# A change to a kernel

A Trainium2 kernel in Tile for eight cores. Each change is traced through the code before it is run; then its result is given, and at the end why.

## The inputs

From the reference program:

~~~python
D_MODEL = 1024
BATCH = 1
SEQ = 2048
DEPTH = 1
CHUNK = 64
MIX_WIDTH = D_MODEL
POOL_WIDTH = MIX_WIDTH // 2
POOL_WINDOWS = (2, 4, 8, 16)
POOL_GROUPS = len(POOL_WINDOWS)
POOL_GROUP_DIM = POOL_WIDTH // POOL_GROUPS
DN_WIDTH = MIX_WIDTH - POOL_WIDTH
DN_HEADS = 4
DN_HEAD_DIM = DN_WIDTH // DN_HEADS
CONV_K = 4
IN_COLS = POOL_WIDTH + 4 * DN_WIDTH + 2 * DN_HEADS
MEM_LEN = 256
XA_HEADS = 4
XA_HEAD_DIM = D_MODEL // XA_HEADS
D_FF = 4 * D_MODEL
EPS = 1e-6
kernel_name = "hymba_pool_gdn_memxattn_layer"
_drawn_inputs = setup_float32
def setup_float32(seed: int = 0) -> dict:
    key = jax.random.key(0)
    ks = jax.random.split(key, 24)
    def nrm(k, shape, scale):
        return jax.random.normal(k, shape, jnp.float32) * scale
    def gain(k, shape):
        return 1.0 + 0.05 * jax.random.normal(k, shape, jnp.float32)
    L = DEPTH
    return {
        "x": nrm(ks[0], (BATCH, SEQ, D_MODEL), 1.0),
        "mem": nrm(ks[1], (BATCH, MEM_LEN, D_MODEL), 1.0),
        "norm_mix_g": gain(ks[2], (L, D_MODEL)),
        "w_in": nrm(ks[3], (L, D_MODEL, IN_COLS), D_MODEL ** -0.5),
        "w_pool": nrm(ks[4], (L, POOL_GROUPS, POOL_GROUP_DIM, POOL_GROUP_DIM), POOL_GROUP_DIM ** -0.5),
        "pool_scale": gain(ks[5], (L, POOL_WIDTH)),
        "conv_w": nrm(ks[6], (L, CONV_K, 3 * DN_WIDTH), CONV_K ** -0.5),
        "a_log": jnp.log(jax.random.uniform(ks[7], (L, DN_HEADS), jnp.float32, 1.0, 16.0)),
        "dt_bias": 0.5 + 0.1 * jax.random.normal(ks[8], (L, DN_HEADS), jnp.float32),
        "dn_out_norm_g": gain(ks[9], (L, DN_HEAD_DIM)),
        "w_out": nrm(ks[10], (L, MIX_WIDTH, D_MODEL), MIX_WIDTH ** -0.5),
        "norm_xattn_g": gain(ks[11], (L, D_MODEL)),
        "mem_norm_g": gain(ks[12], (L, D_MODEL)),
        "w_xq": nrm(ks[13], (L, D_MODEL, D_MODEL), D_MODEL ** -0.5),
        "w_xk": nrm(ks[14], (L, D_MODEL, D_MODEL), D_MODEL ** -0.5),
        "w_xv": nrm(ks[15], (L, D_MODEL, D_MODEL), D_MODEL ** -0.5),
        "w_xo": nrm(ks[16], (L, D_MODEL, D_MODEL), D_MODEL ** -0.5),
        "norm_mlp_g": gain(ks[17], (L, D_MODEL)),
        "w_up": nrm(ks[18], (L, D_MODEL, D_FF), D_MODEL ** -0.5),
        "w_down": nrm(ks[19], (L, D_FF, D_MODEL), D_FF ** -0.5),
        "final_norm_g": gain(ks[20], (D_MODEL,)),
    }
def setup_float32(seed=0):
    import zlib
    import numpy as np
    out = dict(_drawn_inputs(seed))
    spreads = {}
    factors = {'dt_bias': 8.0,
     'dn_out_norm_g': 3.243,
     'norm_xattn_g': 8.0,
     'mem_norm_g': 8.0,
     'norm_mlp_g': 6.526}
    for name, (base, spread) in spreads.items():
        noise = np.random.default_rng([zlib.crc32(name.encode()), seed]).standard_normal(out[name].shape)
        drawn = base * np.exp(spread * noise) if base else spread * noise
        out[name] = __import__('jax').numpy.asarray(drawn.astype(out[name].dtype))
    for name, factor in factors.items():
        out[name] = (out[name] * factor).astype(out[name].dtype)
    return out
def setup_inputs():
    return {k: jnp.asarray(v).astype(jnp.bfloat16) for k, v in setup_float32(0).items()}
~~~

## The kernel

This version passes the check below. Parts that the changes do not touch are left out, as marked.

~~~python
import math
from collections import deque
from contextlib import ExitStack
import concourse.bass as bass
from concourse import mybir
from concourse.libnrt import PhysicalAddress, get_dma_mask_from_physical, logical_to_physical_core_id
AF = mybir.ActivationFunctionType
ALU = mybir.AluOpType
AX = mybir.AxisListType
BF = mybir.dt.bfloat16
F32 = mybir.dt.float32
HF = mybir.dt.float16
P = 128
NCORES = 8
ROWS = 256
HALO = 16
D = 1024
EPS = 1e-6
# ... lines 19 to 39 left out
class Kernel:
# ... lines 41 to 48 left out
    def ps(self, shape, dtype=F32, tag="mm", bufs=None):
        return self.pp.tile(shape, dtype, tag=tag, name=tag, bufs=bufs or (6 if tag == "mm" else 2))
    def copy(self, out, in_, eng=None):
        if eng is None:
            self.rr ^= 1
            eng = "v" if self.rr else "s"
        if eng == "v":
# ... lines 56 to 58 left out
    def rstd_from(self, out, ss, scale, eps_tile, bias=0.0):
        n = ss.shape[0]
        t = self.np.tile([P, ss.shape[1]], F32, name="lnt", tag="lnt%d" % ss.shape[1])
        self.act(t[:n], ss, AF.Ln, bias=eps_tile[:n], scale=scale)
        self.act(out, t[:n], AF.Exp, scale=-0.5)
    def silu_exp(self, x, shape):
        e = self.sp.tile(shape, F32, name="esig", tag="esig", bufs=2)
        self.act(e[:], x, AF.Exp, scale=-1.0)
        self.act(e[:], e[:], AF.Ln, bias=1.0)
# ... lines 68 to 122 left out
    def bcast_load(self, name, n, pool=None, eng=None):
# ... lines 124 to 126 left out
        (eng or self.nc.gpsimd).dma_start(t[:], src.to_broadcast([P, n]))
        return t
    def load_inputs(self):
        nc, ins = self.nc, self.ins
        x = ins["x"]
        self.xt = self.ap.tile([P, 2, D], BF, name="xt")
        self.xh = self.ap.tile([HALO, D], BF, name="xh", tag="zs")
# ... lines 134 to 137 left out
        hs = ((self.pid_s + 7) % 8) * ROWS + (ROWS - HALO)
        rows = lambda i: nc.sync.dma_start(self.xt[:, i, :], x[0, bass.ds(self.pid_s * ROWS + i * P, P), :])
        rows(0)
        nc.sync.dma_start(self.xh[:], x[0, bass.ds(hs, HALO), :])
        rows(1)
        self.w_k = self.load_w("w_in", 1024, 512)
        nc.sync.dma_start(self.w_ba[:], ins["w_in"][0][:, 2560:2568].rearrange("(k p) n -> p k n", p=P))
        self.dtb = self.bcast_load("dt_bias", 4, eng=nc.sync)
        self.alog = self.bcast_load("a_log", 4, eng=nc.sync)
# ... lines 147 to 150 left out
        self.mem = self.ap.tile([P, 2, D], BF, name="mem", tag="mA")
# ... lines 152 to 160 left out
        self.g_xa = self.ap.tile([P, D], BF, name="g_xa")
        nc.sync.dma_start(self.g_xa[:], ins["norm_xattn_g"][0:1, :].to_broadcast([P, D]))
        self.w_pool = self.cp.tile([P, 4, P], BF, name="w_pool")
        nc.sync.dma_start(self.w_pool[:], ins["w_pool"][0].rearrange("g c d -> c g d"))
    def consts(self):
# ... lines 166 to 168 left out
        self.eps = f("eps", [P, 1], F32)
# ... lines 170 to 175 left out
        vec.memset(self.eps[:], EPS)
# ... lines 177 to 184 left out
        vec.tensor_scalar(self.notfirst[:], self.oh[:, 0:1], -1.0, 1.0, ALU.mult, ALU.add)
        cwh = f("cwh", [56, P], HF)
        self.rc = f("rc", [P, HALO], F32)
        vec.tensor_copy(cwh[:], self.cw[:])
        def select(name, dt, op, pattern, base, mult, src=None):
# ... lines 190 to 194 left out
        self.pw = cp.tile([P, HALO], F32, name="pw")
        pool.iota(self.pw[:], pattern=[[1, HALO]], base=1, channel_multiplier=0,
# ... lines 197 to 199 left out
        self.m_str = select("m_str", HF, ALU.is_gt, [[1, P]], 0, -1)
        self.m1 = f("m1", [P, P], HF)
        pool.memset(self.m1[:], 0.0)
        v = self.m1[:].rearrange("p (m s) -> p m s", s=2)
        o = self.onesb[:].rearrange("p (m s) -> p m s", s=2)
        pool.affine_select(out=v[:, :, 1:2], in_=o[:, :, 1:2], compare_op=ALU.is_equal, fill=0.0,
                           base=0, pattern=[[-2, 64], [0, 1]], channel_multiplier=1)
        self.negb, self.mlev = negb, {}
        for b in LEVELS:
            self.mlev[b] = f("mlev%d" % b, [P, 64], HF)
        for b in LEVELS:
            self.level_mask(b)
        pt = self.ps([P, 56], HF, tag="tp")
        nc.tensor.transpose(pt[:], cwh[:], self.ident[:56, :56])
        self.cwT = f("cwT", [P, 56], F32)
        vec.tensor_copy(self.cwT[:], pt[:])
        vec.reciprocal(self.rc[:], self.pw[:])
        self.diag = self.ap.tile([P, 8, 4, P], HF, name="diag", tag="big")
        self.diag_q = self.ap.tile([P, 4, 4, P], HF, name="diag_q")
        self.m_inc = cp.tile([P, P], HF, name="m_inc")
        pool.affine_select(out=self.m_inc[:], in_=self.onesb[:], compare_op=ALU.is_ge, fill=0.0,
                           base=0, pattern=[[1, P]], channel_multiplier=-1)
    def level_mask(self, b):
        m = 64 // b
        v = self.mlev[b][:].rearrange("p (m e) -> p m e", e=b)
        o = self.negb[:, 0:64].rearrange("p (m e) -> p m e", e=b)
        sel = self.nc.gpsimd.affine_select
        sel(out=v, in_=o, compare_op=ALU.is_ge, fill=0.0, base=-b, pattern=[[-2 * b, m], [0, b]], channel_multiplier=1)
        sel(out=v, in_=v, compare_op=ALU.is_ge, fill=0.0, base=2 * b - 1, pattern=[[2 * b, m], [0, b]],
            channel_multiplier=-1)
    def taps(self, t, j):
        return self.diag_q[:, t, j, :] if t < 4 else self.diag[:, t - 4, j, :]
    def make_diag(self, t, eng=None):
        for j in range(4):
            c = j * 12 + t
            if eng is self.nc.scalar:
                eng.activation(self.taps(t, j), self.ident[:], AF.Copy, scale=self.cwT[:, c:c + 1])
            else:
                (eng or self.nc.gpsimd).tensor_scalar(self.taps(t, j), self.ident[:], self.cwT[:, c:c + 1], None,
                                                      ALU.mult)
    def late_consts(self):
        nc, cp = self.nc, self.cp
        self.cnt = cp.tile([P, 4, HALO], F32, name="cnt")
        for g, w in enumerate((2, 4, 8, 16)):
            t = cp.tile([P, HALO], F32, name="cn%d" % g)
            nc.gpsimd.tensor_scalar(t[:], self.rc[:], 1.0 / w, -1.0 / w, ALU.max, ALU.add)
            nc.gpsimd.tensor_scalar(self.cnt[:, g, :], t[:], self.oh[:, 0:1], 1.0 / w, ALU.mult, ALU.add)
    def late_gains(self):
        nc, cp = self.nc, self.cp
        gh = cp.tile([13, P], HF, name="gh")
        nc.vector.tensor_copy(gh[:], self.gains[:])
        return gh
    def gains_T(self, gh):
        nc = self.nc
        pt = self.ps([P, 13], HF, tag="tp")
        nc.tensor.transpose(pt[:], gh[:], self.ident[:13, :13])
        gT = self.cp.tile([P, 13], F32, name="gT")
        self.gmT, self.psT, self.goT = gT[:, 0:8], gT[:, 8:12], gT[:, 12:13]
        return lambda: nc.vector.tensor_copy(gT[:], pt[:])
    def sumsq(self, src, n=P, eng="s", cols=D):
        nc = self.nc
        ss = self.np.tile([P, 1], F32, name="ss", tag="ss", bufs=6)
        junk = self.np.tile([P, D], BF, name="junk", tag="junk" + eng, bufs=1)
        if eng == "s":
            nc.scalar.activation(junk[:n, :cols], src, AF.Square, accum_out=ss[:n])
        else:
            nc.vector.tensor_tensor_reduce(out=junk[:n, :cols], in0=src, in1=src, scale=1.0, scalar=0.0,
                                           op0=ALU.mult, op1=ALU.add, accum_out=ss[:n])
        return ss
    def transposes(self, src, n=P, cut=4, tag="tp"):
        pts = [self.ps([P, hi - lo, n], HF, tag=tag) for lo, hi in ((0, cut), (cut, 8))]
        for k in range(8):
            out = pts[0][:, k, :] if k < cut else pts[1][:, k - cut, :]
            self.nc.tensor.transpose(out, src[:n, k * P:(k + 1) * P], self.ident[:n, :n])
        return pts
    def norm_in(self):
        nc, npool = self.nc, self.np
        self.hT = hT = self.ap.tile([P, 8, HALO + ROWS], HF, name="hT")
        x0, x1 = self.xt[:, 0, :], self.xt[:, 1, :]
        small = lambda: npool.tile([P, 1], F32, name="rs", tag="rs", bufs=8)
# ... lines 280 to 311 stand in the diff
        for _ in range(n):
            self.nc.tensor.matmul(t[:, 0:P], lhsT=self.onesb[:], rhs=self.onesb[:], start=True, stop=True)
    def gain_copy(self, out, pts, gT):
        nc = self.nc
        for k in range(3):
            nc.scalar.activation(out[:, k, :], pts[0][:, k, :], AF.Copy, scale=gT[:, k:k + 1])
        nc.vector.tensor_tensor(out[:, 3:8, :], pts[1][:], bc(gT[:, 3:8], [P, 5, P]), ALU.mult)
    def proj_ba(self):
        nc, hT = self.nc, self.hT
        pb = self.ps([P, 2, 8])
        for i in range(2):
            for k in range(8):
                nc.tensor.matmul(pb[:, i, :], lhsT=hT[:, k, HALO + i * P:HALO + (i + 1) * P], rhs=self.w_ba[:, k, :],
                                 start=(k == 0), stop=(k == 7))
        self.ba = self.ap.tile([P, 2, 8], F32, name="ba")
        nc.vector.tensor_copy(self.ba[:], pb[:])
    def fill(self, n=1):
        for _ in range(n):
            if self.pend:
                self.pend()
                self.pend = None
            if self.units:
                pe, self.pend = self.units.popleft()
                pe()
    def flush(self):
        while self.units or self.pend:
            self.fill()
    def unit(self, pe, ev=None):
        self.units.append((pe, ev))
    def proj_mm(self, w, h, halo=4):
        pr = self.ps([P, halo + ROWS])
        for k in range(8):
# ... lines 344 to 349 stand in the diff
            for j in range(4):
                self.nc.tensor.matmul(pc[:, u, :], lhsT=self.taps(t0 + hp * 2 + u, j),
                                      rhs=raw[:, u, 1 + j:1 + j + ROWS], start=(j == 0), stop=(j == 3))
        return pc
    def raw_tile(self):
        return self.sp.tile([P, 2, 4 + ROWS], HF, name="raw", tag="raw", bufs=4)
    def proj_units(self, name):
        w, t0 = {"q": (self.w_q, 0), "v": (self.w_v, 8)}[name]
        if name == "q":
            dst = self.cs[name] = self.ap.tile([P, 4, ROWS], HF, name="c_q")
        raws, st = {}, {}
        def proj(h):
            def pe():
                if h % 2 == 0:
                    raws[h // 2] = self.raw_tile()
                st[h] = self.proj_mm(w, h)
            def ev():
                self.copy(raws[h // 2][:, h % 2, :], st[h][:], "s")
            return pe, ev
        def conv(hp):
            def pe():
                st["c", hp] = self.conv_mm(raws[hp], t0, hp)
            def ev():
                self.act(dst[:, hp * 2:hp * 2 + 2, :], st["c", hp][:], AF.Silu)
            return pe, ev
        def conv_rows(c):
            def pe():
                pc = st["c", c] = self.ps([P, 4, P])
                for h in range(4):
                    for j in range(4):
                        lo = 1 + j + c * P
                        self.nc.tensor.matmul(pc[:, h, :], lhsT=raws[h // 2][:, h % 2, lo:lo + P],
                                              rhs=self.taps(t0 + h, j), start=(j == 0), stop=(j == 3))
            def ev():
                self.act(self.vk2[:, c, :, 0, :], st["c", c][:], AF.Silu)
            return pe, ev
        cv = conv if name == "q" else conv_rows
        return [proj(0), proj(1), proj(2), cv(0), proj(3), None, cv(1)]
    def zero_x(self, levels):
        for li in levels:
            for c in range(2):
                x = self.X[li, c][:].bitcast(F32).rearrange("p h (m s e) -> p (h m) s e", s=2, e=LEVELS[li] // 2)
                self.nc.gpsimd.memset(x[:, :, 1, :], 0.0)
    def k_path(self):
        nc, sp = self.nc, self.sp
        for t_ in (6, 7):
            self.make_diag(t_)
        self.X = {(li, c): sp.tile([P, 4, P], HF, name="X", tag="X%d%d" % (li, c), bufs=1)
                  for li in range(6) for c in range(2)}
        self.late_consts()
        self.zero_x(range(2))
        self.make_diag(5, nc.vector)
        gh = self.late_gains()
        self.units, self.pend = deque(), None
        self.cs, self.hat = {}, {}
        self.vk2 = self.ap.tile([P, 2, 4, 2, P], HF, name="vk2")
        ck = self.ap.tile([P, 4, ROWS], HF, name="c_k")
        kh = self.ap.tile([P, 4, ROWS], HF, name="h_k")
        raws = [self.raw_tile() for _ in range(2)]
        g = self.ap.tile([P, 2, 4], F32, name="g")
        self.beta = beta = self.ap.tile([P, 2, 4], F32, name="beta")
        t = lambda n, s=(P, 2, 4), d=F32: sp.tile(list(s), d, name=n, bufs=1)
        t1, t2, t3, ea = t("t1"), t("t2"), t("t3"), t("ea", (P, 4))
        def ev_raw(h, pr):
            self.copy(raws[h // 2][:, h % 2, :], pr[:], "sv"[h // 2])
        def silu_k(hp, pc):
            sl = slice(hp * 2, hp * 2 + 2)
            e = self.silu_exp(pc[:], [P, 2, ROWS])
            def mul():
                nc.vector.tensor_tensor(ck[:, sl, :], pc[:], e[:], ALU.mult)
                sq = sp.tile([P, 2, ROWS], BF, name="sq", tag="sq", bufs=2)
                nc.vector.tensor_tensor(sq[:], ck[:, sl, :], ck[:, sl, :], ALU.mult)
                return sq
            return mul
        def norm_k(hp, sq):
            sl = slice(hp * 2, hp * 2 + 2)
            pq = self.ps([P, 2, ROWS])
            nc.tensor.matmul(pq[:], lhsT=self.onesb[:], rhs=sq[:], start=True, stop=True)
            ln = sp.tile([P, 2, ROWS], F32, name="lnq", tag="lnq", bufs=1)
            self.act(ln[:], pq[:], AF.Ln, bias=self.eps[:])
# ... lines 430 to 437 stand in the diff
        g_copy = self.gains_T(gh)
        p2 = self.proj_mm(self.w_k, 2)
        self.copy(raws[0][:, 1, :], p1[:], "v")
        b8, a8 = self.ba[:, :, 0:4], self.ba[:, :, 4:8]
        nc.vector.tensor_tensor(t2[:], a8, mid(self.dtb[:], 2), ALU.add)
        self.act(t1[:], b8, AF.Exp, scale=-1.0)
        self.act(ea[:], self.alog[:], AF.Exp)
        nc.scalar.activation(t3[:], t2[:], AF.Abs)
        self.act(t3[:], t3[:], AF.Exp, scale=-1.0)
        self.act(t3[:], t3[:], AF.Ln, bias=1.0)
        nc.vector.tensor_scalar(t1[:], t1[:], 1.0, None, ALU.add)
        nc.vector.reciprocal(beta[:], t1[:])
        nc.vector.scalar_tensor_tensor(t2[:], t2[:], 0.0, t3[:], ALU.max, ALU.add)
        nc.vector.scalar_tensor_tensor(g[:], t2[:], -1.0, mid(ea[:], 2), ALU.mult, ALU.mult)
        gh16 = t("gh16", (P, 2, 4), HF)
        nc.vector.tensor_scalar(gh16[:], g[:], -30000.0, None, ALU.max)
        gts, self.DTb = [], []
        for c in range(2):
            gt = sp.tile([P, 4, P], HF, name="gt", tag="gt%d" % c, bufs=1)
            gts.append(gt)
            (nc.gpsimd if c else nc.vector).tensor_tensor(gt[:], mid(self.ut[:], 4), bc(gh16[:, c, :], [P, 4, P]),
                                                          ALU.mult)
        for c in range(2):
            dtb = self.ap.tile([P, 4, P], HF, name="dtb%d" % c)
            nc.gpsimd.tensor_tensor(dtb[:], mid(self.m_str[:], 4), bc(beta[:, c, :], [P, 4, P]), ALU.mult)
            self.DTb.append(dtb)
        for t_ in (10, 11):
            self.make_diag(t_)
        self.zero_x(range(2, 6))
        vu, qu, pu = self.proj_units("v"), self.proj_units("q"), self.pool_units()
        self.zs = self.ap.tile([P, 2, 512], HF, name="zs")
        order = [pu[0], pu[1], vu[0], vu[1], vu[2], vu[4], vu[3], vu[6], pu[2], pu[3],
                 qu[0], qu[1], qu[2], qu[4]]
        self.q_conv = [qu[3], qu[6]]
        self.units.extend(order)
        z0 = {}
        def z0_mm(half):
            z0[0] = self.z_mm(0, half, z0.get(0))
        self.unit(lambda: z0_mm(0))
        self.unit(lambda: z0_mm(1), lambda: self.act(self.zs[:, 0, :], z0[0][:], AF.Silu))
        c0 = self.conv_mm(raws[0], 4, 0)
        ev_raw(2, p2)
        mul0 = silu_k(0, c0)
        p3 = self.proj_mm(self.w_k, 3)
        self.copy(raws[1][:, 1, :], p3[:], "v")
        pg = self.ps([P, 3, 8])
        for m, lt in enumerate((self.ut, self.sl, self.onesb)):
            nc.tensor.matmul(pg[:, m], lhsT=lt[:], rhs=gh16[:].rearrange("p c h -> p (c h)"), start=True, stop=True)
        self.dt, self.egb = [], []
        def decay(c):
            pd = self.ps([P, 4, P])
            nc.tensor.matmul(pd[:], lhsT=self.sl[:], rhs=gts[c][:], start=True, stop=True)
            d = self.ap.tile([P, 4, P], HF, name="dt%d" % c)
            self.act(d[:], pd[:], AF.Exp)
            self.dt.append(d)
        decay(0)
        sq0 = mul0()
        c1 = self.conv_mm(raws[1], 4, 1)
        mul1 = silu_k(1, c1)
        decay(1)
        self.fill()
        fin0 = norm_k(0, sq0)
        dtb1 = [sp.tile([P, 4, P], HF, name="dtb1", tag="T%d" % c, bufs=1) for c in range(2)]
        def dtb(c):
            nc.vector.tensor_tensor(self.DTb[c][:], self.dt[c][:], self.DTb[c][:], ALU.mult)
            nc.vector.tensor_tensor(dtb1[c][:], self.DTb[c][:], mid(self.m1[:], 4), ALU.mult)
        g_copy()
        for t_ in (8, 9):
            self.make_diag(t_, nc.vector)
        sq1 = mul1()
        self.fill()
        dtb(0)
        fin0()
        dtb(1)
        self.fill()
        fin1 = norm_k(1, sq1)
        self.window(3, nc.gpsimd)
        fin1()
        self.fill(2)
        self.hat["k"] = kh
# ... lines 518 to 535 left out
    def solve(self):
# ... lines 537 to 571 left out
        for li, b in enumerate(LEVELS):
# ... lines 573 to 586 left out
            for c in C:
                if b < 64:
# ... lines 589 to 596 left out
                    else:
                        nc.vector.tensor_tensor(half(T[c], 0), half(T[c], 0), comp(pt[c]), ALU.add)
# ... lines 599 to 606 left out
                else:
                    nc.vector.tensor_tensor(half(U[c], 1), half(U[c], 1), comp(pu[c]), ALU.add)
# ... lines 609 to 623 left out
    def transitions(self):
# ... lines 625 to 644 left out
        A = apool.tile([P, 4, P], HF, name="A0")
        AT = [apool.tile([P, 4, P], HF, name="AT%d" % c) for c in C]
# ... lines 647 to 665 left out
        p1 = mm4(lambda h: A[:, h, :], lambda h: AT[1][:, h, :])
        p2 = mm4(lambda h: AT[1][:, h, :], lambda h: B[0][:, h, :])
        for v in range(2):
            nc.scalar.copy(self.mine[:, :, v, 0:P], p1[:])
        halves = lambda t: t[:].rearrange("p h (v e) -> p h v e", v=2)
        nc.vector.tensor_tensor(self.mine[:, :, :, P:192], halves(p2), halves(B[1]), ALU.add)
    def broadcast(self, pairs):
        with self.tc.collective(replica_groups=GROUPS, shared_outs=[e for e, _ in pairs], sems=len(pairs)) as cc:
            incs = [cc.remote_dma_broadcast_einops(e, m, remote_sem=sem, repeat="R p f -> S p R f")
                    for sem, (e, m) in zip(cc.sems, pairs)]
            for sem, inc, (e, _) in zip(cc.sems, incs, pairs):
                cc.wait_inc(sem, inc, acquire=[e])
    def exchange(self):
        nc, sp, apool, hT = self.nc, self.sp, self.ap, self.hT
# ... lines 680 to 697 left out
    def beside(self):
# ... lines 699 to 704 left out
        self.hat["q"] = apool.tile([P, 4, ROWS], HF, name="h_q")
        self.act_set(EXPLN)
        self.pq, self.sqs = [], []
        for hp in range(2):
            s2 = cq[:, hp * 2:hp * 2 + 2, :]
            sq = sp.tile([P, 2, ROWS], BF, name="sq", tag="sq", bufs=2)
# ... lines 711 to 730 left out
        for r in range(1, 7):
            c = nc.tensor.matmul(pS[:, r, :], lhsT=ab[:, r, 0:P], rhs=S[:, r, :], start=True, stop=True)
            c = nc.vector.tensor_tensor(S[:, r + 1, :], pS[:, r, :], ab[:, r, P:192], ALU.add)
# ... lines 734 to 737 left out
    def q_sums(self):
        for sq in self.sqs:
            p = self.ps([P, 2, ROWS])
            self.nc.tensor.matmul(p[:], lhsT=self.onesb[:], rhs=sq[:], start=True, stop=True)
            self.pq.append(p)
    def q_norm(self, hp):
        nc, sp = self.nc, self.sp
        cq, qh = self.cs["q"], self.hat["q"]
        ln = sp.tile([P, 2, ROWS], F32, name="lnq", tag="lnq", bufs=1)
        self.act(ln[:], self.pq[hp][:], AF.Ln, bias=self.eps[:])
        rb = sp.tile([P, 2, ROWS], HF, name="rb", tag=("rb", "u1")[hp], bufs=1)
        self.act(rb[:], ln[:], AF.Exp, scale=-0.5, bias=self.nb[:])
# ... lines 750 to 752 left out
    def z_mm(self, i, half=None, pz=None):
        pz = pz or self.ps([P, 512])
        for k in range(8) if half is None else range(half * 4, half * 4 + 4):
            self.nc.tensor.matmul(pz[:], lhsT=self.hT[:, k, HALO + i * P:HALO + (i + 1) * P],
                                  rhs=self.w_z[:, k, :], start=(k == 0), stop=(k == 7))
        return pz
    def pool_units(self):
        self.pool_u = {}
        self.pooled = self.ap.tile([P, 4, ROWS], HF, name="pooled")
        st = {}
        def unit(g):
            def pe():
                st[g] = self.proj_mm(self.w_pl, g, HALO)
            def ev():
                u = self.sp.tile([P, HALO + ROWS], F32, name="pu", tag="gt%d" % g if g < 2 else "pu%d" % g, bufs=1)
# ... lines 768 to 771 left out
    def window(self, g, e):
        sp, W, w = self.sp, HALO + ROWS, 2 << g
        src, step = self.pool_u[g], 1
        while step < w:
            nx = sp.tile([P, W], F32, name="pw", tag="pw")
            lo = 2 * step - 1
            e.tensor_tensor(nx[:, lo:W], src[:, lo:W], src[:, lo - step:W - step], ALU.add)
            src, step = nx, 2 * step
        u, pooled = self.pool_u[g], self.pooled
        f = sp.tile([P, HALO], F32, name="pf", tag="pf")
        e.tensor_tensor(f[:], src[:, HALO:2 * HALO], self.cnt[:, g, :], ALU.mult)
        e.tensor_tensor(pooled[:, g, 0:HALO], f[:], u[:, HALO:2 * HALO], ALU.subtract)
        if e is self.nc.vector:
            e.scalar_tensor_tensor(pooled[:, g, HALO:ROWS], src[:, 2 * HALO:W], 1.0 / w, u[:, 2 * HALO:W],
                                   ALU.mult, ALU.subtract)
        else:
            e.tensor_scalar(src[:, 2 * HALO:W], src[:, 2 * HALO:W], 1.0 / w, None, ALU.mult)
            e.tensor_tensor(pooled[:, g, HALO:ROWS], src[:, 2 * HALO:W], u[:, 2 * HALO:W], ALU.subtract)
# ... lines 790 to 815 left out
    def mem_stats(self):
# ... lines 817 to 819 left out
        for i in range(2):
            junk = self.np.tile([P, D], BF, name="junk", tag="junks", bufs=1)
            nc.scalar.activation(junk[:], self.mem[:, i, :], AF.Square, accum_out=self.mss[:, i:i + 1])
    def mem_rstd(self):
        self.rstd_from(self.mrs[:], self.mss[:], 1.0 / D, self.eps)
    def mem_scale(self):
        self.mhn = []
        for i in range(2):
            t = self.np.tile([P, D], HF, name="hn", tag="hn")
            self.nc.vector.tensor_scalar(t[:], self.mem[:, i, :], self.mrs[:, i:i + 1], None, ALU.mult)
            self.mhn.append(t)
    def mem_T(self, i):
        if i == 0:
            self.mT = self.ap.tile([P, 8, ROWS], HF, name="mT", tag="mA")
        pts = self.transposes(self.mhn[i])
        out = self.mT[:, :, i * P:(i + 1) * P]
        self.nc.vector.tensor_tensor(out[:, 0:4, :], pts[0][:], bc(self.gmT[:, 0:4], [P, 4, P]), ALU.mult)
        self.nc.vector.tensor_tensor(out[:, 4:8, :], pts[1][:], bc(self.gmT[:, 4:8], [P, 4, P]), ALU.mult)
    def mem_k(self, half, eng=None):
# ... lines 839 to 844 left out
        if half:
            self.copy(self.kvmine[:, 0:256], self.pk[:], eng)
# ... lines 847 to 858 left out
    def pool_out(self):
        nc = self.nc
        self.yT = self.keep.tile([P, 8, ROWS], HF, name="yT")
        banks = []
        for u in range(2):
            pm = self.ps([P, 2, ROWS])
# ... lines 865 to 879 left out
    def scan(self):
        nc, sp = self.nc, self.sp
        C, H = (0, 1), range(4)
        self.hx = self.keep.tile([P, 2, D], F32, name="hx")
# ... lines 884 to 907 left out
        self.rstd_from(ro[0][:], so[0][:], 1.0 / P, self.eps)
        for h in H:
            nc.scalar.activation(scr[1][:], po[1][:, h, :], AF.Square, accum_out=so[1][:, h:h + 1])
        self.rstd_from(ro[1][:], so[1][:], 1.0 / P, self.eps)
        self.norms = [RowNorm(self, i, fast=not i) for i in C]
        na, nb = self.norms
        self.nT = self.keep.tile([P, 8, ROWS], HF, name="nT")
# ... lines 915 to 937 left out
        na.add(0, self.wph[0, 0], self.xt[:, 0, :])
        self.wout(0, 1, 1)
        na.add(1, self.wph[0, 1], self.xt[:, 0, :])
# ... lines 941 to 944 left out
        for j in range(2):
            nb.add(j, self.wph[1, j], self.xt[:, 1, :])
        nb.scale(self.g_xa)
    def to_root(self, cc, sems, r0, n, y, every, bounds):
        nc, tc = self.nc, self.tc
        o = self.out[0].rearrange("(r t) (q d) -> q t r d", t=ROWS, q=P // n)[:, r0:r0 + n]
        pieces = list(zip(bounds, bounds[1:]))
        for arm in tc.SwitchCoreId([ENG.Pool]):
# ... lines 953 to 958 left out
            for sem, e, (lo, hi) in zip(sems, every, pieces):
                if rank:
                    cc.remote_dma(e[:, rank - 1, :], y[(lo, hi)][:], remote_sem=sem, pid=pa.pnc,
# ... lines 962 to 964 left out
        for e, (lo, hi) in zip(every, pieces):
            last = r0 + n == ROWS
            own = y[(lo, hi)][:]
            (nc.scalar if last else nc.sync).dma_start(
                o[:, :, 0, lo:hi] if n < P else o[0, :, 0, lo:hi], own)
            for q in range(P // n):
                (nc.scalar if last and q % 2 else nc.sync).dma_start(o[q, :, 1:, lo:hi], e[q * n:(q + 1) * n])
    def tail(self):
# ... lines 973 to 976 left out
        g_ml = self.bcast_load("norm_mlp_g", D, apool, nc.sync)
        g_fi = self.bcast_load("final_norm_g", D, apool, nc.sync)
        w_up = [self.load_w("w_up", j * 512, 512, pool=self.lw if j % 3 == 0 else None, after=sent)
                for j in range(8)]
        w_dn = [self.load_w("w_down", 0, D, k0=4 * j, nk=4, pool=self.lw if j % 3 == 0 else None) for j in range(8)]
        h = self.hx
        R = [slice(i * P, (i + 1) * P) for i in range(2)]
        new = lambda name, dt=HF, tag=None: apool.tile([P, 8, ROWS], dt, name=name, tag=tag or name)
# ... lines 985 to 993 left out
        def scores(i, hps=(0, 1)):
# ... lines 995 to 998 left out
            for hp in hps:
# ... lines 1000 to 1008 left out
                for u in range(2):
                    hh = hp * 2 + u
                    self.act(pr[:, hh, :], p[:, u, :], AF.Exp, scale=1.0 / 16.0, bias=mx[:, hh:hh + 1],
                             accum_out=sm[:, hh:hh + 1])
        def soft(i):
            pr, sm, _ = pS[i]
# ... lines 1015 to 1038 left out
        def xo(i, j, ks=range(8)):
# ... lines 1040 to 1044 left out
            if 7 in ks:
                self.norms[i].add(j, ph)
# ... lines 1047 to 1071 left out
        aT = apool.tile([P, 32, ROWS], BF, name="aT")
# ... lines 1073 to 1084 left out
        for r0, n in ((128, 64), (192, 32), (224, 32)):
            q, w = P // n, D // (P // n)
# ... lines 1087 to 1094 left out
            nc.vector.tensor_reduce(part[:], self.ident[:].rearrange("p (a m) -> p m a", a=q), axis=AX.X, op=ALU.add)
# ... lines 1096 to 1106 left out
        for m in range(12, 32, 2):
            up(range(m, m + 2), slice(0, ROWS))
        batches = ((0, 128, (0, 512, 1024), (0, 512, 1024)), (128, 64, (0, 512), (0, 512)),
                   (192, 32, (0, 256), (0, 256)), (224, 32, (0, 256), (0, 256)))
        every = [[apool.tile([P, NCORES - 1, hi - lo], BF, name="every%d_%d" % (r0, lo)) for lo, hi in zip(b, b[1:])]
                 for r0, _, _, b in batches]
# ... lines 1113 to 1117 left out
        with self.tc.collective(replica_groups=GROUPS, shared_outs=[e[:] for e in flat], sems=len(flat) + 1) as cc:
            passed = cc.remote_sem_update_broadcast(cc.sems[-1]).ins.remote_sem_inc()
            free = deque(cc.sems)
            for (r0, n, steps, bounds), ev in zip(batches, every):
                sems = [free.popleft() for _ in ev]
                nrm = na if n == P else BatchNorm(self, r0, n, hb[r0], fold[n], g_fq[n])
                nrm.start(len(steps) - 1)
                q, w = P // n, D // (P // n)
                for j, (lo, hi) in enumerate(zip(steps, steps[1:])):
                    pd = self.ps([P, hi - lo])
                    for k in range(32):
                        for u in range(q):
                            nc.tensor.matmul(pd[u * n:(u + 1) * n, :], lhsT=aT[:, k, r0:r0 + n],
                                             rhs=w_dn[k // 4][:, k % 4, u * w + lo:u * w + hi],
                                             start=(k == 0), stop=(k == 31))
                        if k * (hi - lo) >= 3300 and late:
                            late.popleft()()
                    nrm.add_cols(j, lo, hi, pd)
# ... lines 1136 to 1141 left out
class BatchNorm:
    def __init__(self, kern, r0, n, h, fold, g):
        self.k, self.h, self.fold, self.g, self.n = kern, h, fold, g, n
    def start(self, n):
        self.ss = self.k.np.tile([P, n], F32, name="ss%d" % n, tag="ss%d" % n, bufs=4)
    def add_cols(self, j, lo, hi, psum):
        k, nc = self.k, self.k.nc
        sl = slice(lo, hi)
        nc.vector.tensor_tensor(self.h[:, sl], psum[:], self.h[:, sl], ALU.add)
        junk = k.np.tile([P, D], BF, name="junk", tag="junks", bufs=1)
        nc.scalar.activation(junk[:, sl], self.h[:, sl], AF.Square, accum_out=self.ss[:, j:j + 1])
    def scale_cols(self, g, bounds):
        k, nc = self.k, self.k.nc
        w = bounds[-1]
        lo, hi = slice(0, w // 2), slice(w // 2, w)
        hg = k.ap.tile([P, w // 2], F32, name="hg%d" % w)
        nc.gpsimd.tensor_tensor(hg[:], self.h[:, lo], self.g[:, lo], ALU.mult)
        m = self.ss.shape[1]
        tot = k.ps([P, 1], tag="tp")
        for j in range(m):
            nc.tensor.matmul(tot[:], lhsT=self.fold[:], rhs=self.ss[:, j:j + 1], start=(j == 0), stop=(j == m - 1))
        rs = k.np.tile([P, 1], F32, name="rs", tag="rs", bufs=8)
        k.rstd_from(rs[:], tot[:], 1.0 / D, k.eps)
        y = k.sp.tile([P, w], BF, name="yout", tag="yout%d" % w)
        nc.scalar.activation(y[:, lo], hg[:], AF.Copy, scale=rs[:])
        nc.vector.scalar_tensor_tensor(y[:, hi], self.h[:, hi], rs[:], self.g[:, hi], ALU.mult, ALU.mult)
        return {tuple(bounds): y}
class RowNorm:
    def __init__(self, kern, i, fast=False):
        self.fast = fast
        self.k, self.h = kern, kern.hx[:, i, :]
        self.ss = None
    def start(self, n):
        self.ss = self.k.np.tile([P, n], F32, name="ss%d" % n, tag="ss%d" % n, bufs=4)
    def add(self, j, psum, res=None):
# ... lines 1177 to 1179 left out
    def add_cols(self, j, lo, hi, psum, res=None):
        k, nc = self.k, self.k.nc
        sl = slice(lo, hi)
        n = self.ss.shape[1]
        if j < n - 1:
            nc.vector.tensor_tensor(self.h[:, sl], psum[:], (self.h if res is None else res)[:, sl], ALU.add)
        else:
            self.bias = k.np.tile([P, 1], F32, name="bias", tag="rs", bufs=8)
            part = self.ss[:, 0:1]
            if n > 2:
                part = k.np.tile([P, 1], F32, name="part", tag="rs", bufs=8)
                nc.vector.tensor_reduce(part[:], self.ss[:, 0:n - 1], axis=AX.X, op=ALU.add)
                part = part[:]
            nc.vector.tensor_tensor(self.h[:, sl], psum[:], (self.h if res is None else res)[:, sl], ALU.add)
            nc.vector.tensor_scalar(self.bias[:], part, 1.0 / D, EPS, ALU.mult, ALU.add)
        junk = k.np.tile([P, D], BF, name="junk", tag="junks", bufs=1)
        nc.scalar.activation(junk[:, sl], self.h[:, sl], AF.Square, accum_out=self.ss[:, j:j + 1])
    def rstd(self):
        k, nc = self.k, self.k.nc
        rs = k.np.tile([P, 1], F32, name="rs", tag="rs", bufs=8)
        n = self.ss.shape[1]
        k.rstd_from(rs[:], self.ss[:, n - 1:n], 1.0 / D, self.bias)
        return rs
    def scale_cols(self, g, bounds):
# ... lines 1204 to 1206 left out
        lo, hi = pieces[0]
        hg = k.ap.tile([P, hi - lo], F32, name="hg%d" % len(bounds))
        k.nc.gpsimd.tensor_tensor(hg[:], self.h[:, lo:hi], g[:, lo:hi], ALU.mult)
        rs = self.rstd()
        y[lo, hi] = t = tile(hi - lo)
        k.nc.scalar.activation(t[:], hg[:], AF.Copy, scale=rs[:])
        for lo, hi in pieces[1:]:
            y[lo, hi] = t = tile(hi - lo)
            k.nc.vector.scalar_tensor_tensor(t[:], self.h[:, lo:hi], rs[:], g[:, lo:hi], ALU.mult, ALU.mult)
        return y
    def scale(self, g):
        k, nc = self.k, self.k.nc
        self.hn = k.np.tile([P, D], HF, name="hn", tag="hn")
# ... lines 1220 to 1223 left out
        rs = self.rstd()
        for sl in half:
            if self.fast and sl is half[0]:
                nc.scalar.activation(self.hn[:, sl], hg[:], AF.Copy, scale=rs[:])
            else:
                self.scaled = nc.vector.scalar_tensor_tensor(self.hn[:, sl], self.h[:, sl], rs[:], g[:, sl], ALU.mult,
                                                             ALU.mult)
    def to(self, outT):
        k, nc = self.k, self.k.nc
        for j in range(2):
            pt = k.ps([P, 4, P], HF, tag="tp")
            for c in range(4):
                nc.tensor.transpose(pt[:, c, :], self.hn[:, (j * 4 + c) * P:(j * 4 + c + 1) * P], k.ident[:])
            k.copy(outT[:, j * 4:j * 4 + 4, :], pt[:], "vs"[j] if self.fast else "sv"[j])
~~~

## The check

Each version is built for the chip and then run in the instruction-level simulator with its race detector on. The run must end, and the outputs must be finite and agree with the reference within bounds. A version can fail by a data race, a semaphore race, a deadlock, NaN or inf, wrong values, a read of memory that it has not written, or a refusal by the build. The simulator fills memory that was never written with NaN and refuses most reads of bytes that still belong to an earlier tile. Tile gives a tile its slot at its first write; tiles of one tag take their slots in the order in which the code first writes them, while other ready work may be reordered; a deadlock over slots is found when the kernel is built. The race detector takes semaphore waits and drains, with what follows from them, as order. Queue order serves between TensorE's matmuls and transposes, except in the row-tile case below; on another engine it does not order a compute instruction's write after an earlier compute instruction's read, whatever the distance. It also counts as data races, when nothing orders them, two engines on one PSUM bank and 32-partition quadrant, reads included; two matmuls from different row tiles of one tiling mode into one bank and quadrant; and two Pool instructions in which different Q7 cores both read or both write the same 16 partitions, the cores being counted from each operand's start partition. A wait on an engine's compute instruction covers its earlier compute instructions. Most reads of SBUF or PSUM bytes last written under another tensor's name are refused, padding included.

## Change 1, to the kernel above

~~~diff
--- before.py
+++ after.py
@@ -280,32 +280,34 @@
         warm = self.ps([P, 512])
         self.warm(warm, 31)
         rs = [small() for _ in range(3)]
-        ssh = self.sumsq(self.xh[:], HALO, eng="v")
-        ss1 = self.sumsq(self.xt[:, 1, 0:512], eng="v", cols=512)
-        bias1 = small()
-        nc.vector.tensor_scalar(bias1[:], ss1[:], 1.0 / D, EPS, ALU.mult, ALU.add)
-        ss0 = self.sumsq(x0)
-        self.rstd_from(rs[0][:], ss0[:], 1.0 / D, self.eps)
+        bias = [small(), small()]
+        def half_sum(i):
+            ss = self.sumsq(self.xt[:, i, 0:512], eng="v", cols=512)
+            nc.vector.tensor_scalar(bias[i][:], ss[:], 1.0 / D, EPS, ALU.mult, ALU.add)
+        half_sum(0)
+        ss0 = self.sumsq(self.xt[:, 0, 512:D], cols=512)
+        self.rstd_from(rs[0][:], ss0[:], 1.0 / D, bias[0])
+        ssh = self.sumsq(self.xh[:], HALO)
         self.rstd_from(rs[2][:HALO], ssh[:HALO], 1.0 / D, self.eps)
         ss1 = self.sumsq(self.xt[:, 1, 512:D], cols=512)
-        self.rstd_from(rs[1][:], ss1[:], 1.0 / D, bias1)
+        self.rstd_from(rs[1][:], ss1[:], 1.0 / D, bias[1])
         hn = [npool.tile([P, D], HF, name="hn", tag="hn") for _ in range(2)]
         hnh = self.ap.tile([HALO, D], HF, name="hnh", tag="c_q")
         rh = small()
         nc.vector.tensor_scalar(hn[0][:], x0, rs[0][:], None, ALU.mult)
+        half_sum(1)
+        gT = self.cwT[:, 48:56]
+        pts = self.transposes(hn[0], cut=3)
+        self.gain_copy(hT[:, :, HALO:HALO + P], pts, gT)
         nc.vector.tensor_tensor(rh[:HALO], rs[2][:HALO], self.notfirst[:HALO], ALU.mult)
         nc.vector.tensor_scalar(hnh[:], self.xh[:], rh[:HALO], None, ALU.mult)
         nc.vector.tensor_scalar(hn[1][:], x1, rs[1][:], None, ALU.mult)
-        gT = self.cwT[:, 48:56]
-        pts = self.transposes(hn[0], cut=3)
-        self.gain_copy(hT[:, :, HALO:HALO + P], pts, gT)
         self.warm(warm, 3)
         ph = self.ps([P, 8, HALO], HF)
         for k in range(8):
             nc.tensor.transpose(ph[:, k, :], hnh[:, k * P:(k + 1) * P], self.ident[:HALO, :HALO])
         nc.vector.tensor_tensor(hT[:, :, 0:HALO], ph[:], bc(gT, [P, 8, HALO]), ALU.mult)
         pts = self.transposes(hn[1], cut=3, tag="mm")
-        self.warm(warm, 8)
         self.gain_copy(hT[:, :, HALO + P:], pts, gT)
         self.make_diag(4, nc.vector)
     def warm(self, t, n):
@@ -344,6 +346,15 @@
             self.nc.tensor.matmul(pr[:], lhsT=w[:, k, h * P:(h + 1) * P], rhs=self.hT[:, k, HALO - halo:],
                                   start=(k == 0), stop=(k == 7))
         return pr
+    def proj_pair(self, w, h, halo=4):
+        prs = [self.ps([P, halo + ROWS]) for _ in range(2)]
+        for lo, hi in ((0, halo + P), (halo + P, halo + ROWS)):
+            for u in range(2):
+                for k in range(8):
+                    self.nc.tensor.matmul(prs[u][:, lo:hi], lhsT=w[:, k, (h + u) * P:(h + u + 1) * P],
+                                          rhs=self.hT[:, k, HALO - halo + lo:HALO - halo + hi],
+                                          start=(k == 0), stop=(k == 7))
+        return prs
     def conv_mm(self, raw, t0, hp):
         pc = self.ps([P, 2, ROWS])
         for u in range(2):
@@ -430,8 +441,7 @@
             rb = sp.tile([P, 2, ROWS], HF, name="rb", tag="rb", bufs=1)
             self.act(rb[:], ln[:], AF.Exp, scale=-0.5)
             return lambda: nc.vector.tensor_tensor(kh[:, sl, :], ck[:, sl, :], rb[:], ALU.mult)
-        p0 = self.proj_mm(self.w_k, 0)
-        p1 = self.proj_mm(self.w_k, 1)
+        p0, p1 = self.proj_pair(self.w_k, 0)
         self.mem_stats()
         ev_raw(0, p0)
         self.proj_ba()
~~~

### Trace

1. The diff, hunk by hunk.
   - `norm_in`, sums: the row sum of block 0 is split into a Vector half (`half_sum(0)`) and a Scalar half. The halo sum moves from Vector to Scalar. Block 1's Vector half moves below the `hn[0]` scale. Tags touched: `ss` (bufs 6), `rs` (bufs 8), `junkv`, `junks`.
   - `norm_in`, order: `transposes(hn[0])` and `gain_copy` move above the `rh`, `hnh` and `hn[1]` writes, and `self.warm(warm, 8)` goes.
   - New `proj_pair`: two `mm` PSUM tiles, column ranges 0:132 and 132:260.
   - `k_path`: `p0, p1 = self.proj_pair(self.w_k, 0)` replaces two `proj_mm` calls.

2. Does `half_sum(1)` run before its bias is read? The code order is: `bias = [small(), small()]`; `half_sum(0)` writes `bias[0]`; `rstd_from(rs[0][:], ss0[:], 1.0 / D, bias[0])` reads it; then `ss1 = self.sumsq(self.xt[:, 1, 512:D], cols=512)`; then `self.rstd_from(rs[1][:], ss1[:], 1.0 / D, bias[1])`. That last line executes `self.act(t[:n], ss, AF.Ln, bias=eps_tile[:n], scale=scale)` with `eps_tile` = `bias[1]`. The only writer of `bias[1]` is the `tensor_scalar` in `half_sum(1)`, which the code calls later, after `nc.vector.tensor_scalar(hn[0][:], x0, rs[0][:], ...)`. Between the definition of `half_sum` and that `rstd_from` line, the only calls are `half_sum(0)` and the sums and rstds. So at the trace of the Ln, `bias[1]` has had no write.

3. What does Tile make of that? Dependencies come from the tile's access history in traced order: a read recorded before any write has no producer, and the later `tensor_scalar` becomes a write after a read. It is therefore ordered after the Ln, not before it. Tile gives a slot at the first write, so at the read the tile has no slot at all. The result is either a refused read of an unallocated tile at build or a read of bytes never written. Could a reordering save it? Other ready work may be reordered, but the write carries the dependency on the read, so the scheduler may not move it ahead.

4. Are the calls perhaps deferred? `rstd_from` is printed in full: it calls `self.act` at once. `act` itself lies in omitted lines, yet its result is consumed by the next line, `self.act(out, t[:n], AF.Exp, scale=-0.5)`, and other callers use it as an immediate issue. `half_sum` is a plain closure called at once. Nothing in the printed lines queues the Ln. The `pend` and `units` machinery is created in `k_path` and is not involved.

5. Could `bias[1]` be an alias of `bias[0]`? `small` is `npool.tile([P, 1], F32, name="rs", tag="rs", bufs=8)`, called twice, giving two tiles of one tag with 8 slots. They are distinct. The tag's earlier tiles are the three `rs`. First writes come in code order: `bias[0]`, `rs[0]`, `rs[2]`, `rs[1]`, then `bias[1]`, then `rh`: six tiles in eight slots, so no slot is recycled before this and no stale tile stands behind the read.

6. What would the read yield if it built? `bias[1]` at its first use: memory never written, which the simulator fills with NaN. The Ln would give NaN for the rows of block 1, then `rs[1]`, `hn[1]` and half of `hT`. The first symptom is the unwritten read itself. A tile with a read but no previous write could equally be stopped during scheduling, as its slot is given only at a first write; how that is classed depends on the builder. The root event is a read before any write.

7. The old text for comparison: `bias1 = small()` and its `tensor_scalar` stood above `self.rstd_from(rs[1][:], ss1[:], 1.0 / D, bias1)`. The move of the second half-sum below `hn[0]` crossed its reader.

8. `ss` slots: `ss` tiles in order: half 0, `ss0`, `ssh`, `ss1`, half 1: five in six. `junkv` is one buffer used twice, Vector only; `junks` thrice, Scalar only. Later writers wait for releases of earlier ones; no circular wait arises. `sumsq(self.xh[:], HALO)` writes `junk[:16, :1024]`, in shape.

9. `proj_pair` arithmetic. Each tile is [128, 260] F32, 1040 bytes, one 2 KiB bank. First range 0:132 reads `hT` columns 12:144, the second 132:260 reads 144:272; together the old `HALO - halo:`. Trip lo=0, u=0, k=0 starts, k=7 stops; then u=1 in another bank; then lo=132, u=0 with `start=True` in the first bank. The Trainium skill's PSUM page says a `first_mm` clears the written bits of the whole bank but not the data, and the first group is already finished, so columns 0:132 keep their sums. `w[:, k, (h+u)*P:...]` with h=0 covers 0:256 of 512. All on TensorE in queue order and one full row tile. This closes cleanly.

10. `mm` rotation: two tiles are taken at once of six; `warm` and `ph` and the two `pts` of `tag="mm"` precede, and their readers are already traced. `p0` is read by `ev_raw(0, p0)` and `p1` by the later `self.copy(raws[0][:, 1, :], p1[:], "v")`, with `proj_ba` and `p2` between, as before. No cycle shows.

11. Moved `gain_copy`: `hT` columns 16:144 now precede `hnh` and `hn[1]` on Vector; `gT` from `self.cwT[:, 48:56]` is read only after `consts` writes it. `pts` use tag `tp`, two banks, freed by `gain_copy`. Removing `warm(warm, 8)` drops only writes of a scratch bank.

12. Weighing. The pair projection, slots and moved copies close. The read of `bias[1]` ahead of its only write is certain on every schedule and comes early in the kernel. The forecast is a failure by a read of memory that was never written, with a small chance that it is met as a builder refusal or as NaN.

Verdict before the run: it reads memory that it has not written, or goes out of bounds (chance of passing: 3 in 100).

### Result

The version read memory that it had not written, or went out of bounds.

~~~text
concourse.bass_interp.WorkerFailure: Worker process crashed during simulation: 1 (exit code 1), 2 (exit code 1), 3 (exit code 1), 4 (exit code 1), 5 (exit code 1), 6 (exit code 1), 7 (exit code 1), 8 (exit code 1)
Worker 1 raised RuntimeError: Attempt to read data for sbuf tensor rs_257 (id: 54) accessed memory that's uninitialized
(The other workers' errors are in this exception's `raised`, and on stderr.)
~~~

## Trying a fix

Step 2 found this fault. `rs_257` is a tile of `name="rs"`, which `small()` gives; by that step it is `bias[1]`, read as the Ln bias for `rs[1]` before `half_sum(1)` writes it. A repair must trace that write first. Moving only the reader keeps block 0's scale ahead of block 1's sum.

~~~diff
--- before.py
+++ after.py
@@ -291,5 +291,4 @@
         self.rstd_from(rs[2][:HALO], ssh[:HALO], 1.0 / D, self.eps)
         ss1 = self.sumsq(self.xt[:, 1, 512:D], cols=512)
-        self.rstd_from(rs[1][:], ss1[:], 1.0 / D, bias[1])
         hn = [npool.tile([P, D], HF, name="hn", tag="hn") for _ in range(2)]
         hnh = self.ap.tile([HALO, D], HF, name="hnh", tag="c_q")
@@ -297,4 +296,5 @@
         nc.vector.tensor_scalar(hn[0][:], x0, rs[0][:], None, ALU.mult)
         half_sum(1)
+        self.rstd_from(rs[1][:], ss1[:], 1.0 / D, bias[1])
         gT = self.cwT[:, 48:56]
         pts = self.transposes(hn[0], cut=3)
~~~

`bias[1]` is now written by `half_sum(1)` before the Ln reads it, and `rs[1]` is still written before `hn[1]` uses it. The `rs` tiles stay six in eight slots and the `ss` tiles five in six, so no circular wait arises. The paired projection restarts a bank only after its first group is finished, as `proj_ba` does. The remaining risk is a second fault that the crash hid in the reordered part or in `proj_pair`; none shows. Chance of passing: 92 in 100.

The patched version passed the check.

The run confirms that writing `bias[1]` ahead of its Ln removes the refused read, and that `proj_pair` passes with it; the patched version was not run on a chip. The patch cures the fault and keeps the whole change. It gives up block 1's Ln and Exp running ahead of `half_sum(1)`, which the data forbids anyway. Calling `half_sum(1)` above the old `rstd_from` line would also mend it, but ahead of the `hn[0]` scale.

## Why change 1 failed

Tile takes dependencies from the order in which the code accesses a tile, so the call that writes a bias has to stand above the call that reads it. Before the change, the `tensor_scalar` that wrote `bias1` stood above its `rstd_from`.

A chip would be harmed too: the code makes the Ln use whatever bytes the slot holds as its bias, so `rs[1]` and block 1's normalized rows would be wrong.

The trace in hindsight. The forecast was right, and by the real cause: step 2 and the order in step 3, the write after the read, decide the case and hold. Recounted: five `ss` tiles in six slots, six `rs` first writes in the order given in step 5, 260 F32 columns making 1040 bytes, and `hT` columns 12:144 and 144:272. In the patched version `bias[1]` is first written before `rs[1]`, still six tiles in eight slots.

The result settles the doubt left open in steps 3, 6 and 12: the kernel built, and the simulator refused the read itself, before any NaN was reported. The read reached an SBUF tensor, `rs_257`, so the first outcome named in step 3, a refused read of an unallocated tile at build, does not fit the run. Step 4 rested partly on the left-out body of `act`; the message agrees with immediate issue.

The pair projection that step 9 closed stays in the patched version, which passed.

To carry over. When a change turns a computation into a helper closure called at several places, check for each tile that the call which writes it stands above the first line that reads it, since Tile takes dependencies from code order.
